# A change to a kernel

A Trainium2 kernel in Tile. Each change is traced through the code before it is run; then its result is given, and at the end why.

## The inputs

From the reference program:

~~~python
D_MODEL = 2048
BATCH = 1
SEQ = 256
DEPTH = 1
SSM_WIDTH = D_MODEL // 2
SSM_GROUP = 16
SSM_GROUPS = SSM_WIDTH // SSM_GROUP
SSM_STATE = 64
ATTN_WIDTH = D_MODEL - SSM_WIDTH
HEAD_DIM = 128
N_HEADS = ATTN_WIDTH // HEAD_DIM
DILATED_BRANCHES = ((128, 1), (512, 4), (2048, 16))
FFN_HIDDEN = ((8 * D_MODEL + 3 * 256 - 1) // (3 * 256)) * 256
IN_PROJ_WIDTH = SSM_WIDTH + 3 * ATTN_WIDTH
N_MOD = 6
DT_MIN = 1e-3
DT_MAX = 1e-1
NORM_EPS = 1e-6
MASK_VALUE = -1e30
CHUNK = 64
N_META = 16
D_MIX = D_MODEL
D_POOL = D_MIX // 2
POOL_WINDOWS = (2, 4, 8, 16)
N_POOL_GROUPS = len(POOL_WINDOWS)
POOL_GROUP = D_POOL // N_POOL_GROUPS
D_ATT = D_MIX - D_POOL
N_HEADS_2 = D_ATT // HEAD_DIM
D_IN = D_POOL + 3 * D_ATT + N_HEADS_2
D_FF = ((8 * D_MODEL // 3 + 255) // 256) * 256
Q_BLOCK = 128
EPS = 1e-6
_drawn_inputs = setup_inputs
def setup_inputs(seed=0):
    out = dict(first_inputs(seed))
    for name, value in second_inputs(seed + 1).items():
        if name != "x":
            out[name + "_2"] = value
    return out
def setup_inputs(seed=0):
    import zlib
    import numpy as np
    out = dict(_drawn_inputs(seed))
    spreads = {}
    factors = {'norm1_w': 8.0,
     'ssm_a_re': 64.0,
     'ssm_a_im': 64.0,
     'ssm_log_dt': 64.0,
     'ssm_b_re': 64.0,
     'ssm_b_im': 64.0,
     'ssm_c_re': 64.0,
     'ssm_c_im': 64.0,
     'q_norm_w': 8.0,
     'k_norm_w': 8.0,
     'norm2_w': 8.0,
     'ffn1_norm_2': 11.368,
     'q_norm_2': 128.667,
     'k_norm_2': 101.287,
     'ffn2_norm_2': 10.932,
     'mix_norm_2': 4.001,
     'b_forget_2': 33.024,
     'pool_scale_2': 8.0}
    for name, (base, spread) in spreads.items():
        noise = np.random.default_rng([zlib.crc32(name.encode()), seed]).standard_normal(out[name].shape)
        drawn = base * np.exp(spread * noise) if base else spread * noise
        out[name] = __import__('jax').numpy.asarray(drawn.astype(out[name].dtype))
    for name, factor in factors.items():
        out[name] = (out[name] * factor).astype(out[name].dtype)
    return out
~~~

## The kernel

This version passes the check below. Parts that the changes do not touch are left out, as marked.

~~~python
import math
from contextlib import ExitStack
import numpy as np
import concourse.bass as bass
import concourse.tile as tile
from concourse import mybir
F32 = mybir.dt.float32
F32R = mybir.dt.float32r
I32 = mybir.dt.int32
AF = mybir.ActivationFunctionType
ALU = mybir.AluOpType
AX = mybir.AxisListType
PSUM = bass.MemoryType.PSUM
P = 128
D = 2048
NK = D // P
S = 256
NM = 16
L = S + NM
FH = 5632
HEADS = 8
PAIRS = 32
# ... lines 23 to 31 left out
def const_table():
# ... lines 33 to 35 left out
    for col, t0, ns in ((0, 0, 128), (128, 128, 256)):
# ... lines 37 to 40 left out
        c[:, C_CNT + col:C_CNT + col + ns] = cnt
        c[:, C_DIST + col:C_DIST + col + ns] = np.where(cnt > 0, d, 1e32)
    c[:, C_MASK:C_MASK + 144] = np.where(np.arange(144)[None, :] <= t + NM, 0.0, -1e30)
    c[:, C_MASK + 144:C_MASK + 416] = np.where(np.arange(272)[None, :] <= t + NM + 128, 0.0, -1e30)
# ... lines 45 to 59 left out
class Net:
    def __init__(self, tc, a):
        self.tc, self.nc, self.a = tc, tc.nc, a
        self.items = []
        self.kt = 2
# ... lines 65 to 67 left out
        self.late, self.normed, self.adas, self.rank, self.evac = [], {}, {}, 0, 30
    def pool(self, name, bufs=1, psum=False, side=None):
        kw = dict(name=name, bufs=bufs)
        if psum:
            kw["space"] = PSUM
        if side:
            kw["side"] = side
        cm = self.tc.tile_pool(reuse_waits="tile", **kw)
        p = cm.__enter__()
        self.open[name] = cm
        return p
    def close(self, name):
        self.open.pop(name).__exit__(None, None, None)
    def do(self, fn):
        self.items.append((None, fn))
    def weight(self, src, *fns, raw=False):
        box = {}
        for i, fn in enumerate(fns):
            self.items.append(((src, raw, i, len(fns), box), fn))
    def collect(self, fn):
        old, self.items = self.items, []
        fn()
        new, self.items = self.items, old
        return new
    @staticmethod
    def weave(main, extra, a=0.0, b=1.0):
        n, m, out, j = len(main), len(extra), [], 0
        for i, it in enumerate(main):
            out.append(it)
            while j < m and (i + 1) / n >= a + (b - a) * (j + 1) / (m + 1):
                out.append(extra[j])
                j += 1
        return out + extra[j:]
    def fetch(self, src, raw, i, parts, box):
        _, x, y = src.shape
        if i == 0:
            if x * y > 1024 or self.half is None:
                t = self.rawp.tile([P, 2048], F32, tag="raw", name="raw")
# ... lines 106 to 111 left out
    def part(self, src, raw, i, parts, box):
        _, x, y = src.shape
        n = x // parts
        r = box["r"][:, i * n:(i + 1) * n]
        if raw:
            return r
        hl = self.hlp.tile([P, 2, 1024], F32R, tag="hl", name="hl")[:, :, :n * y].rearrange("p t (x y) -> p t x y", x=n)
        self.split(hl, r)
        return hl
    def look(self):
        spec = self.spec
        while self.near < len(spec) and (spec[self.near][1] or self.out <= 2) and self.near < self.holds[0]:
            while self.far < len(spec) and self.far <= self.near + 3:
                self.fetch(*spec[self.far])
                self.far += 1
            self.got[self.near] = self.part(*spec[self.near])
            self.out += not spec[self.near][1]
            self.near += 1
    def run(self):
        self.spec = [it[0] for it in self.items if it[0] not in (None, HOLD)]
        self.got, self.near, self.far, self.out, self.holds, at = {}, 0, 0, 0, [], 0
        for sp, fn in self.items:
            if sp == HOLD:
                self.holds.append(at + 1)
            at += sp not in (None, HOLD)
        self.holds.append(1 << 30)
        at = 0
        for sp, fn in self.items:
            if sp in (None, HOLD):
                if sp:
                    self.holds.pop(0)
                fn()
                continue
            self.look()
            self.out -= not sp[1]
            fn(self.got.pop(at))
            at += 1
            for q in self.pending:
                q[0] -= 0.2 if sp[1] else 1.0
            while any(q[0] <= 0 for q in self.pending):
                self.pending.pop(next(i for i, q in enumerate(self.pending) if q[0] <= 0))[1]()
        self.flush()
    def urgent(self, n, fn):
        def f(*args):
            if not n:
                return fn(*args)
            old, self.rank = self.rank, n
            with self.tc.high_priority(offset=n):
                fn(*args)
            self.rank = old
        return f
    def defer(self, n, fn):
        self.pending.append([n - 0.01, self.urgent(self.rank, fn)])
        return self.pending[-1]
    def force(self, task):
        for i, q in enumerate(self.pending):
            if q is task:
                self.pending.pop(i)[1]()
                return
    def flush(self):
        while self.pending:
            self.pending.pop(0)[1]()
# ... lines 174 to 178 left out
    def chunk(self, w, r0, c0, k0, k1, kk, xs, cols, done, st=None, stat="w", nc_=512):
        ka, kn = (0, kk) if isinstance(kk, int) else kk
        st = {} if st is None else st
        per = 512 // cols if cols <= 256 else 1
        nb = nc_ // P
        def bank(i):
            if i not in st:
                st[i] = self.psg.tile([P, 512], F32, tag="g", name="g")
            return st[i]
        def step(k, n):
            def fn(hl):
                if stat == "w":
                    for b in range(nb):
                        ps = bank(b // per)
                        o = ps[:, (b % per) * cols:(b % per + 1) * cols]
                        for i in range(n):
                            x = xs(k + i)
                            c = slice(b * P, (b + 1) * P)
                            self.mm3(o, hl[:, 0, i, c], hl[:, 1, i, c], x[:, 0], x[:, 1],
                                     k + i == ka and b % per == 0, k + i == kn - 1 and b % per == per - 1)
                        if k + n == kn and b % per == per - 1:
                            self.urgent(self.evac, done)(b // per, ps)
                else:
                    for t in range(2):
                        ps = bank(t)
                        c = slice(t * P, (t + 1) * P)
                        for i in range(n):
                            x = xs(k + i)
                            self.mm3(ps, x[:, 0, c], x[:, 1, c], hl[:, 0, i], hl[:, 1, i], k + i == ka, k + i == kn - 1)
                        if k + n == kn:
                            self.urgent(self.evac, done)(t, ps)
            return fn
        k = k0
        while k < k1:
            n = min(self.kt, k1 - k)
            src = w[r0 + k * P:r0 + (k + n) * P, c0:c0 + nc_].rearrange("(k p) n -> p k n", p=P)
            self.weight(src, *[step(k + i, min(2, n - i)) for i in range(0, n, 2)])
            k += n
        return st
    def split(self, hl, x):
        self.nc.scalar.activation(hl[:, 0], x, AF.Copy)
        self.nc.vector.tensor_tensor(hl[:, 1], x, hl[:, 0].bitcast(F32), op=ALU.subtract)
# ... lines 221 to 254 left out
    def setup(self):
# ... lines 256 to 261 left out
        self.adp = self.pool("ada")
        cst = self.cp.tile([P, C_N], F32, name="cst")
        crow = self.cp.tile([NK, P], F32, name="crow")
# ... lines 265 to 274 left out
        for t, x in ((self.ones, 1.0), (self.onesd, 1.0 / D), (self.onesh, 1.0 / P), (self.eps, EPS),
# ... lines 276 to 278 left out
        self.psa = self.pool("psa", 4, psum=True)
# ... lines 280 to 282 left out
        self.qkt = up.tile([P, 16, S], F32, name="qk1")
        self.x1 = self.pool("x1")
        self.hp = self.pool("res", side="right")
        self.h = self.hp.tile([P, NK, L], F32, name="h")
        self.sp = self.pool("ssm", side="right")
        tp = self.tp = self.pool("start", side="right")
        self.xt = []
        for t in range(2):
            x = tp.tile([P, D], F32, name=f"xt{t}")
            nc.sync.dma_start(x, a["x"][0, t * P:(t + 1) * P, :])
            self.xt.append(x)
        pc = self.psa.tile([P, 512], F32, tag="a", name="ps_c")
        nc.tensor.transpose(pc[:, :NK], crow, self.id[:NK, :NK])
        self.cs = self.vp.tile([P, 16, 63], F32, name="cs")
        nc.gpsimd.memset(self.cs, 0.0)
        s.activation(self.cs[:, :, 31], pc[:, :NK], AF.Silu)
        nc.scalar.dma_start(cst[:, P:], a["cst"][:, P:])
        self.xin = [None] * NK
        rows = tp.tile([P, P], F32, name="rows")
        nc.gpsimd.memset(rows, 0.0)
        at, col = 0, {}
        for n in ("norm1_w", "norm2_w", "ffn1_norm_2", "mix_norm_2", "ffn2_norm_2", "pool_scale_2", "ssm_d",
                  "q_norm_w", "k_norm_w", "q_norm_2", "k_norm_2"):
            x = a[n]
            x = x.rearrange("o (k p) -> (o k) p", p=P) if len(x.shape) == 2 else \
                x.rearrange("o (k b) c -> (o k) (b c)", b=8)
            m = x.shape[0]
            nc.scalar.dma_start(rows[at:at + m, :], x)
            col[n] = (at, at + m)
            at += m
        brow = tp.tile([96, P], F32, name="brow")
        nc.scalar.dma_start(brow, a["b_ada"].rearrange("o (k p) -> (o k) p", p=P))
        self.rows, self.brow, self.col = rows, brow, col
    def vectors(self):
        nc, v = self.nc, self.nc.vector
        rows, brow, col = self.rows, self.brow, self.col
# ... lines 319 to 323 left out
        V = lambda n: vec[:, col[n][0]:col[n][1]]
# ... lines 325 to 329 left out
        for i, (n, f) in enumerate((("q_norm_w", -0.5 * QS), ("k_norm_w", -0.5), ("q_norm_2", -0.5 * QS),
# ... lines 331 to 335 left out
    def x_norm(self, t):
        nc, tp = self.nc, self.tp
        s, v = nc.scalar, nc.vector
        if t == 0:
            self.rx = self.x1.tile([P, S], F32, name="rx")
        j = tp.tile([P, D], F32, tag="xj", name="xj")
        ss = tp.tile([P, 1], F32, tag="ss", bufs=2, name="ss")
        s.activation(j, self.xt[t], AF.Square, accum_out=ss)
        v.tensor_scalar(ss, ss, 1.0 / D, None, op0=ALU.mult)
        r = self.rsqrt(tp, ss, 1, EPS, f"x{t}")
        dg = tp.tile([P, P], F32, tag="dg", bufs=2, name="dg")
# ... lines 347 to 350 left out
    def x_turn(self, i):
        nc = self.nc
        ps = self.psa.tile([P, 512], F32, tag="a", name="ps_x")
        if i == 8:
            m = self.tp.tile([P, D], F32, tag="xj", name="meta")[:NM]
            nc.scalar.dma_start(m, self.a["meta_tokens_2"])
            self.meta = m
        elif i == 9:
            for k in range(NK):
                nc.tensor.transpose(ps[:, k * NM:(k + 1) * NM], self.meta[:, k * P:(k + 1) * P], self.id[:NM, :NM])
            nc.scalar.copy(self.h[:, :, :NM], ps[:, :NK * NM].rearrange("p (k t) -> p k t", k=NK))
            self.close("start")
        else:
# ... lines 364 to 366 left out
            nc.scalar.copy(self.h[:, k:k + 4, NM + t * P:NM + (t + 1) * P], ps.rearrange("p (a b) -> p a b", a=4))
    def ada_wide(self, c0, w=512):
        nc = self.nc
        st = {}
        n = 512 * self.kt // w
        def step(k):
            def fn(raw):
                for i in range(n):
                    r = raw[:, i, :]
                    if k + i == 0:
                        st["a"] = self.adp.tile([P, w], F32, tag="adw", bufs=1, name="ada_acc")
                        nc.vector.tensor_scalar(st["a"], r, self.cs[:, 0, 31:32], None, op0=ALU.mult)
                    else:
                        nc.vector.scalar_tensor_tensor(st["a"], r, self.cs[:, k + i, 31:32], st["a"], op0=ALU.mult,
                                                       op1=ALU.add)
                if k + n == NK:
                    self.defer(1, col)
            return fn
        def col():
            pc = self.psa.tile([P, 512], F32, tag="a", name="ps_adc")
            m, b = c0 // P, w // P
            for i in range(b):
                nc.tensor.matmul(pc[:, i:i + 1], st["a"][:, i * P:(i + 1) * P], self.ones[:, 0:1], start=True, stop=True)
            self.have |= set(range(m, m + b))
            nc.vector.tensor_tensor(self.mod[:, m:m + b], pc[:, 0:b], self.bada[:, m:m + b], op=ALU.add)
        wa = self.a["w_ada"][0]
        for k in range(0, NK, n):
            self.weight(wa[k * P:(k + n) * P, c0:c0 + w].rearrange("(k p) n -> p k n", p=P), step(k), raw=True)
    def ada_part(self, *c0, n=256):
        nc = self.nc
        st = {}
        R, B = len(c0), n // P
        m0, dm = c0[0] // P, (c0[-1] - c0[0]) // P // max(R - 1, 1)
        def step(r, k):
            def fn(raw):
                if r == k == 0:
                    st["a"] = self.psa.tile([P, 512], F32, tag="a", name="ps_ada")
                for j in range(4):
# ... lines 405 to 413 stand in the diff
            for b in range(B):
                nc.tensor.matmul(pc[:, b * R:(b + 1) * R], sb[:, b * P:(b + 1) * P], self.cst[:, C_SEL:C_SEL + R], start=True,
                                 stop=True)
            v = lambda t: t[:, m0:m0 + 16 * R].rearrange("p (r b) -> p r b", r=R)[:, :, :B] if dm == 16 else \
                t[:, m0:m0 + B * R].rearrange("p (r b) -> p r b", r=R)
            assert R == 1 or dm == 16 or dm == B
            for c in c0:
                self.have |= set(range(c // P, c // P + B))
            nc.vector.tensor_tensor(v(self.mod), pc[:, :B * R].rearrange("p (b r) -> p r b", r=R), v(self.bada), op=ALU.add)
        w = self.a["w_ada"][0]
        for r, c in enumerate(c0):
            for k in range(0, NK, 4):
                src = w[k * P:(k + 4) * P, c:c + n].rearrange("(k p) n -> p k n", p=P)
                self.weight(src, step(r, k), raw=True)
    def ssm_setup(self):
        nc, a = self.nc, self.a
        v, s = nc.vector, nc.scalar
        sp = self.sp
        tp = self.tp0
        raw = tp.tile([32, 3, P], F32, name="s_raw")
# ... lines 434 to 443 left out
        are, aim, ldt = prm[:, 0:32], prm[:, 32:64], prm[:, 64:96]
# ... lines 445 to 466 left out
        bre, bim = sp.tile([P, 32], F32, name="s_abr"), sp.tile([P, 32], F32, name="s_abi")
        mul(bre, mag, cs)
        mul(bim, mag, sn)
        self.r2 = sp.tile([P, 32], F32, name="s_r2")
# ... lines 471 to 489 left out
        self.fa = sp.tile([P, PAIRS, 8], F32, name="s_fa")
        self.fb = sp.tile([P, PAIRS, 16], F32, name="s_fb")
# ... lines 492 to 498 left out
    def ssm_load(self, nm):
        nc, a = self.nc, self.a
        if nm == "b_re":
            self.tp0 = self.pool("ssm0", side="right")
            self.comp, self.sw = {}, {}
        tp = self.tp0
        w = tp.tile([32, 2048], F32, tag="s_w", bufs=1, name="s_w")
        if nm[0] == "b":
            nc.scalar.dma_start(w, a["ssm_" + nm][0].rearrange("(i g) n c -> i (g n c)", g=2))
            wv = w.rearrange("p (m c) -> p c m", c=16)
        else:
            for g in range(2):
                nc.scalar.dma_start(w.rearrange("p (c g n) -> p c g n", g=2, c=16)[:, :, g],
                                    a["ssm_" + nm][0].rearrange("(i g) c n -> i g c n", g=2)[:, g])
            wv = w.rearrange("p (c m) -> p c m", c=16)
        self.sw[nm] = wv
    def ssm_turn(self, nm):
        nc, a, tp, comp, s = self.nc, self.a, self.tp0, self.comp, self.nc.scalar
        wv = self.sw.pop(nm)
        if True:
# ... lines 519 to 521 left out
            comp[nm] = tp.tile([P, 16, PAIRS], F32, name="s_" + nm)
            s.copy(comp[nm].rearrange("p a b -> p (a b)"), ps)
    def ssm_bc(self):
        sp, tp, v, comp = self.sp, self.tp0, self.nc.vector, self.comp
        bre, bim, zr, zi = self.bcz
        mul = lambda o, x, y: v.tensor_tensor(o, x, y, op=ALU.mult)
        B = self.B = sp.tile([P, 2, 2, 16, PAIRS], F32, name="s_B")
        C = self.C = sp.tile([P, 4, 16, PAIRS], F32, name="s_C")
# ... lines 530 to 543 left out
        cmul(B[:, 0, 1], B[:, 1, 1], zr, zi, comp["b_re"], comp["b_im"])
        cmul(B[:, 0, 0], B[:, 1, 0], bre, bim, B[:, 0, 1], B[:, 1, 1])
        cmul(C[:, 0], C[:, 1], bre, bim, comp["c_re"], comp["c_im"], neg=True)
        v.tensor_copy(C[:, 2], comp["c_re"])
        v.tensor_scalar(C[:, 3], comp["c_im"], -1.0, None, op0=ALU.mult)
        self.close("ssm0")
    def ssm_buffers(self):
        nc = self.nc
        sp = self.sj = self.pool("ssmj", side="right")
        self.hst = [sp.tile([P, 4, P + 1], F32, name=f"s_h{i}") for i in range(2)]
        for t in self.hst:
            nc.gpsimd.memset(t[:, :, 0:1], 0.0)
        self.zb = sp.tile([P, 2, 4, 2, 2, 16], F32, name="s_zb")
        self.zc = [sp.tile([P, 4, 4, 2, 16], F32, name=f"s_zc{i}") for i in range(2)]
        self.d0 = sp.tile([P, 4, P], F32, name="s_d0")
        self.us = sp.tile([P, 4, P], F32, name="s_us")
        for t in [self.zb, self.d0, self.us] + self.zc:
            nc.gpsimd.memset(t, 0.0)
    def ssm(self, j):
# ... lines 563 to 565 left out
        T = lambda n, sh, bufs=1: self.sj.tile(sh, F32, tag="j_" + n, bufs=bufs, name="j_" + n)
# ... lines 567 to 577 left out
        def s0():
            zb, zc = self.zb, self.zc[j % 2]
            for g in range(2):
                h = slice(64 * g, 64 * g + 64)
                for ri in range(2):
                    s.copy(zb[h, ri, :, :, g, :], self.B[h, ri, :, :, pr].rearrange("p l c i -> p i l c"))
                s.copy(zc[h, :, :, g, :], self.C[h, :, :, pr].rearrange("p x c i -> p x i c"))
# ... lines 585 to 593 left out
        def s1():
# ... lines 595 to 608 left out
            Z["k0"] = T("k0", [P, 4, 32], 2)
            v.tensor_tensor(Z["k0"], pk[:, None, :32].to_broadcast([P, 4, 32]),
                            self.cst[:, C_BM:C_BM + P].rearrange("p (i c) -> p i c", i=4), op=ALU.mult)
        def s2():
            W, us = Z["W"], self.us
            s.copy(self.d0[:, :, 1:], self.r2[:, pr, None].to_broadcast([P, 4, P - 1]))
            Sx = Z["S"] = []
            for ri in range(2):
# ... lines 617 to 620 left out
                Sx.append(ps.rearrange("p (i k) -> p i k", i=4))
# ... lines 622 to 626 left out
        def s3():
            t1, t2, t3 = Z["t"]
            Sx, sn, cs = Z["S"], Z["sn"], Z["cs"]
# ... lines 630 to 647 left out
        def s6():
            zc = self.zc[j % 2]
            py = self.psa.tile([P, 512], F32, tag="a", name="ps_y")
            mm(py[:, 0:P], Z["k0"].rearrange("p i c -> p (i c)"), u[:, 0, :], start=True, stop=False)
# ... lines 652 to 658 left out
            v.scalar_tensor_tensor(u.rearrange("p a b -> p (a b)"), u.rearrange("p a b -> p (a b)"), self.dskip[:, j:j + 1],
                                   py[:, :S], op0=ALU.mult, op1=ALU.add)
        return [self.urgent(0, f) for f in (load, s0, s1, s2, s3, s4, s5, s6)]
    def qk_norm(self, i):
        nc, tp = self.nc, self.ap
        s, v = nc.scalar, nc.vector
        for x in range(2):
            dst = self.qkt[:, 8 * x + 2 * i:8 * x + 2 * i + 2].rearrange("p a b -> p (a b)")
            sq = tp.tile([P, 512], F32, tag="qk_sq", bufs=2, name="qk_sq")
# ... lines 668 to 676 left out
            self.defer(1, rest)
            self.late.append(rest)
    def attn1(self, h):
# ... lines 680 to 685 left out
        T = lambda n, sh, bufs=2: tp.tile(sh, F32, tag="a1_" + n, bufs=bufs, name="a1_" + n)
# ... lines 687 to 694 left out
        for t, c in enumerate(halves):
            v.tensor_reduce(sm[:, t:t + 1], p[:, c], axis=AX.X, op=ALU.max, negate=True)
        for t, c in enumerate(halves):
            s.activation(p[:, c], p[:, c], AF.Exp, bias=sm[:, t:t + 1])
        for t, c in enumerate(halves):
# ... lines 700 to 702 left out
        for t, c in enumerate(halves):
            s.activation(p[:, c], p[:, c], AF.Copy, scale=sm[:, 4 + t:5 + t])
        pts = T("pt", [P, 384])
        def turn():
            pt = self.psa.tile([P, 512], F32, tag="a", name="ps_pt")
            for i, c in enumerate((0, 128, 256)):
                nc.tensor.transpose(pt[:, i * P:(i + 1) * P], p[:, c:c + P], self.id)
            s.copy(pts, pt[:, :384])
        def out():
# ... lines 712 to 715 left out
            self.split(self.att[h], po[:, :S])
        self.defer(2, turn)
        self.defer(3, out)
    def block1(self):
        nc, a = self.nc, self.a
        v, s = nc.vector, nc.scalar
        w_in = a["w_in"][0]
        qkt = self.qkt
        def xs(k):
            if not self.xin[k]:
                build_xin(k - k % 2, k - k % 2 + 2)()
# ... lines 727 to 741 left out
                s.copy(o, ps) if first else v.tensor_tensor(o, ps, o, op=ALU.add)
            return f
        def ev_qk(c, x, first):
            def f(b, ps):
                j = 8 * x + 4 * c + 2 * b
                o = qkt[:, j:j + 2].rearrange("p a b -> p (a b)")
                s.copy(o, ps) if first else v.tensor_tensor(o, ps, o, op=ALU.add)
            return f
        def build_xin(k0, k1):
            def f():
                if self.xin[k0]:
                    return
                self.force(self.adas[P * k0])
                n = k1 - k0
                g = self.vp.tile([P, 4], F32, tag="g1", bufs=2, name="g1")[:, :n]
                v.scalar_tensor_tensor(g, self.mod[:, 16 + k0:16 + k1], 1.0, self.norm1[:, k0:k1], op0=ALU.add, op1=ALU.mult)
                for k in range(k0, k1):
                    t = self.vp.tile([P, L], F32, tag="sq", bufs=2, name="h1")[:, :S]
                    v.scalar_tensor_tensor(t, self.h[:, k, NM:], g[:, k - k0:k - k0 + 1], self.rx, op0=ALU.mult, op1=ALU.mult)
                    x = self.xin[k] = self.x1.tile([P, 2, S], F32R, name=f"xin{k}")
# ... lines 762 to 798 stand in the diff
        bl = []
        w = C(lambda: ada_xin(0, 2, bl))
        self.items += self.weave(w, [D_(f) for f in pre], 0.1, 0.5)
        w = C(lambda: ada_xin(2, 4, bl))
        w = self.weave(w, [D_(lambda i=i: self.x_turn(i)) for i in range(2, 10)], 0.0, 0.9)
        self.items += self.weave(w, C(lambda: u_part(0, 0, 2)), 0.43, 0.85)
        ld, tn = (lambda n: lambda: self.ssm_load(n)), (lambda n: lambda: self.ssm_turn(n))
# ... lines 806 to 861 stand in the diff
                    j = 4 * n + 2 * b + i
                    assert gate + j in self.have
                    v.scalar_tensor_tensor(self.h[:, j, NM:], ps[:, i * S:(i + 1) * S], self.mod[:, gate + j:gate + j + 1],
                                           self.h[:, j, NM:], op0=ALU.mult, op1=ALU.add)
                    if then:
                        then(j)
            return f
        def ev_glu(c):
            def f(b, ps):
                t = self.yp.tile([P, 2, 2, P], F32, tag="sg", bufs=2, name="sg")
                tf = t.rearrange("p a b c -> p (a b c)")
                s.activation(tf, ps, AF.Sigmoid)
                j = 4 * c + 2 * b
                v.tensor_tensor(tf, tf, self.u[:, j:j + 2].rearrange("p a b c -> p (a b c)"), op=ALU.mult)
                for i in range(2):
                    d = self.act[j + i]
                    src = t[:, i].rearrange("p t k -> p k t")
                    o = lambda x: d[:, x].rearrange("p (k t) -> p k t", t=2)
                    s.copy(o(0), src)
                    v.tensor_tensor(o(1), src, o(0).bitcast(F32), op=ALU.subtract)
            return f
        def near(j):
# ... lines 884 to 905 stand in the diff
            self.g2 = self.vp.tile([P, NK], F32, name="g2")
            v.scalar_tensor_tensor(self.g2, self.mod[:, 64:80], 1.0, self.norm2, op0=ALU.add, op1=ALU.mult)
            self.close("yp")
            self.close("attn")
            self.close("u")
            self.close("ada")
            self.xp = self.pool("xp", side="left")
            self.fp = self.adp = self.pool("ffn", side="right")
            self.rb = self.rms(False, self.look)
            self.close("psa")
            self.close("psg")
            self.psg = self.pool("psg", 6, psum=True)
            self.psa = self.pool("psa", 2, psum=True)
            for k in range(0, 8, 2):
                build2(k)()
        def build2(k0):
            def f():
                for k in range(k0, k0 + 2):
                    t = self.fp.tile([P, S], F32, tag="h2", bufs=2, name="h2")
                    v.scalar_tensor_tensor(t, self.h[:, k, NM:], self.g2[:, k:k + 1], self.rb, op0=ALU.mult, op1=ALU.mult)
                    self.xin[k] = x = self.xp.tile([P, 2, L], F32R, tag="xin", bufs=NK, name="xin")
                    self.shifted(x[:, :, :S], t, self.mod[:, 48 + k:49 + k])
            return f
        self.items.append((HOLD, pre_ffn))
        self.kt = 4
        w = self.collect(lambda: self.ffn(a["w_ffn_gate"][0], a["w_ffn_up"][0], a["w_ffn_down"][0], S, None,
                                          ev_out_f=lambda n, half: ev_out(80, n, (lambda j: self.scaled(j, self.ffn1n, 0, L))
                                                                          if half else None)))
        for i in range(8, NK, 2)[::-1]:
            w.insert((i - 8) // 2 + 1, D_(build2(i)))
        g = 256 * 0
        self.items += C(lambda: [self.ada_part(5 * D + c) for c in range(0, g, 256)])
        wide = C(lambda: [self.ada_wide(5 * D + c, min(512, D - c)) for c in range(g, D, 512)])
        self.items += self.weave(w, wide, 0.15, 0.36)
    def square(self, j, t0, n):
        nc = self.nc
        h = self.h[:, j, t0:t0 + n]
        if j == 0:
            self.acc = self.vp.tile([P, L], F32, tag="acc", name="acc")[:, :n]
            nc.scalar.activation(self.acc, h, AF.Square)
            return
        sq = self.vp.tile([P, L], F32, tag="sq", bufs=2, name="sq")[:, :n]
        nc.scalar.activation(sq, h, AF.Square)
        nc.vector.tensor_tensor(self.acc, self.acc, sq, op=ALU.add)
    def rms(self, full=True, then=None):
        n = self.acc.shape[1]
# ... lines 952 to 956 left out
    def scaled(self, j, g, t0, n):
        nc = self.nc
        x = self.xin[j] = self.xp.tile([P, 2, L], F32R, tag="xin", bufs=NK, name="xin")
# ... lines 960 to 963 left out
        self.square(j, t0, n)
    def set_rb(self):
        def f():
            self.rb = self.rms()
        self.defer(2, f)
    def ffn(self, wg, wu, wd, n, scaled, ev_out_f, stat="w"):
        nc = self.nc
        v, s = nc.vector, nc.scalar
        per = 2 if n == S else 1
        xs = lambda k: self.xin[k][:, :, :n]
        hid = {}
        sg = {}
        def ev_gate(c):
            def f(b, ps):
                w = per * n
                t = self.fp.tile([P, w], F32, tag="sg%d" % per, bufs=6 // per, name="sg")
# ... lines 980 to 986 left out
        def ev_up(c):
            def f(b, ps):
                w = per * n
                t = sg.pop((c, b))
                if scaled:
                    r = self.fp.tile([P, w], F32, tag="up", bufs=2, name="up")
# ... lines 993 to 996 left out
                for i in range(per):
                    d = self.fp.tile([P, 2, L], F32R, tag="hid", bufs=24, name="hid")
                    self.split(d[:, :, :n], t[:, i * n:(i + 1) * n])
# ... lines 1000 to 1002 left out
        for half, nch in enumerate((6, 5)):
            k0 = 4 * c
            for _ in range(nch):
                self.chunk(wg, 0, 512 * c, 0, NK, NK, xs, n, ev_gate(c))
                self.chunk(wu, 0, 512 * c, 0, NK, NK, xs, n, ev_up(c))
                c += 1
            kn = 4 * nch
            for m in range(4):
                self.chunk(wd, k0 * P, 512 * m, 0, kn, kn, lambda k, k0=k0: hid[k0 + k][:, :, :n], n,
                           ev_out_f(m, half), stat=stat)
# ... lines 1013 to 1016 left out
    def block2(self):
# ... lines 1018 to 1028 left out
        def mix():
            self.flush()
            self.close("ffn")
            self.close("psa")
            self.close("psg")
            self.psg = self.pool("psg", 5, psum=True)
            self.psa = self.pool("psa", 3, psum=True)
            self.fp = self.pool("mix", side="right")
# ... lines 1037 to 1040 left out
        w_in = a["w_in_2"][0]
        xs = lambda k: self.xin[k]
        xq = lambda k: self.xin[k][:, :, NM:]
        st = {}
        def f_load():
            fw = self.fp.tile([P, NK, 8], F32, name="fw")
            nc.scalar.dma_start(fw, w_in[:, 4096:4104].rearrange("(k p) n -> p k n", p=P))
# ... lines 1048 to 1051 left out
            fr = st["fr"] = self.fp.tile([P, 2, NK, P], F32R, tag="A", name="fr")
# ... lines 1053 to 1056 left out
        def f_gate():
            fr = st["fr"]
            ps = self.psa.tile([P, 512], F32, tag="a", name="ps_f")
            for k in range(NK):
                x = self.xin[k]
                self.mm3(ps[:, :L], fr[:, 0, k], fr[:, 1, k], x[:, 0], x[:, 1], k == 0, k == NK - 1)
            tt = self.fp.tile([P, 8, L], F32, tag="B", name="f_t")
# ... lines 1064 to 1089 left out
            self.att = self.fp.tile([P, 8, 2, S], F32R, tag="A", name="att")
            self.att = [self.att[:, i] for i in range(8)]
            self.p2 = self.fp.tile([P, 8, L], F32, tag="B", name="p2")
        def ev_qk2(kind, c):
            n = S if kind == "q" else L
            per = 2 if kind == "q" else 1
            wcol = 2 if kind == "q" else 3
            def f(b, ps):
                w = n * per
                d = self.fp.tile([P, w], F32, tag=kind + "2", bufs=4 if kind == "q" else 8, name="qk2")
                rb = self.rb[:, None, NM:].to_broadcast([P, 2, S]) if kind == "q" else self.rb
                v.tensor_tensor(self.v2(d, per), self.v2(ps[:, :w], per), rb, op=ALU.mult)
                sq = self.fp.tile([P, 512], F32, tag="sq2", bufs=2, name="sq2")[:, :w]
# ... lines 1103 to 1108 left out
                self.defer(1 + b * 0.5, rest)
# ... lines 1110 to 1112 left out
        def ev_v2(c):
            def f(b, ps):
                t = self.fp.tile([P, L], F32, tag="vf", bufs=3, name="vf")
                v.tensor_tensor(t, ps[:, :L], self.rb, op=ALU.mult)
                def rest():
                    pt = self.psa.tile([P, 512], F32, tag="a", name="ps_vt")
                    nc.tensor.transpose(pt[:, 0:128], t[:, NM:NM + P], self.id)
                    nc.tensor.transpose(pt[:, 128:256], t[:, NM + P:], self.id)
                    nc.tensor.transpose(pt[0:NM, 256:384], t[:, 0:NM], self.id)
                    vt = self.fp.tile([P, 3, P], F32, tag="vt", bufs=8, name="vt")
                    s.copy(vt[:, 0:2].rearrange("p a b -> p (a b)"), pt[:, 0:256])
                    s.copy(vt[0:NM, 2], pt[0:NM, 256:384])
                    self.vt2[4 * c + b] = vt
                self.defer(1 + b * 0.5, rest)
# ... lines 1127 to 1131 left out
        for c in range(2):
            self.chunk(w_in, 0, 2048 + 512 * c, 0, NK, NK, xs, L, ev_qk2("k", c))
            if c == 0:
                self.do(f_gate)
            self.chunk(w_in, 0, 3072 + 512 * c, 0, NK, NK, xs, L, ev_v2(c))
            self.chunk(w_in, 0, 1024 + 512 * c, 0, NK, NK, xq, S, ev_qk2("q", c))
            if c == 0:
                m0 = len(self.items)
        m1 = len(self.items)
        for c in range(2):
            self.chunk(w_in, 0, 512 * c, 0, NK, NK, xs, L, ev_p(c))
        m2 = len(self.items)
        ins = [(m0 + 1 + (m1 - m0 - 1) * i // 4, i) for i in range(4)]
        ins += [(m1 + 1 + (m2 - m1 - 1) * i // 4, 4 + i) for i in range(4)]
        for p, i in sorted(ins, reverse=True):
            self.items.insert(p, (None, lambda i=i: self.attn2(i)))
        def ev_add(n, last):
            def f(b, ps):
                for i in range(2):
                    j = 4 * n + 2 * b + i
                    v.tensor_tensor(self.h[:, j, NM:], self.h[:, j, NM:], ps[:, i * S:(i + 1) * S], op=ALU.add)
                    if last:
                        self.scaled(j, self.ffn2n, NM, S)
            return f
        def new_xp():
            self.flush()
            self.close("mix")
            self.xp = self.pool("xp", side="right")
        for n in range(4):
            self.chunk(a["w_out_2"][0], 1024, 512 * n, 0, 8, 8, lambda k: self.att[k], S, ev_add(n, 0))
# ... lines 1162 to 1164 left out
        def pool_step(g0):
            def fn(hl):
                for g in range(g0, g0 + 2):
                    ps = self.psg.tile([P, 512], F32, tag="g", name="g")
                    for b in range(2):
                        for k in range(2):
# ... lines 1171 to 1173 left out
                            self.mm3(ps[:, b * S:(b + 1) * S], hl[:, 0, kk, c], hl[:, 1, kk, c], x[:, 0], x[:, 1],
                                     k == 0 and b == 0, k == 1 and b == 1)
                    for b in range(2):
# ... lines 1177 to 1179 left out
                        s.activation(d[:, 0], ps[:, b * S:(b + 1) * S], AF.Copy, scale=sc)
                        v.scalar_tensor_tensor(d[:, 1], ps[:, b * S:(b + 1) * S], sc, d[:, 0].bitcast(F32), op0=ALU.mult,
# ... lines 1182 to 1184 left out
        for n in range(4):
            self.chunk(a["w_out_2"][0], 0, 512 * n, 0, 8, 8, lambda k: self.act[k], S, ev_add(n, 1))
            if n == 0:
                self.items.insert(-2, (None, new_xp))
        def pre():
            self.flush()
            self.close("win")
            self.close("psa")
            self.close("psg")
            self.psg = self.pool("psg", 6, psum=True)
            self.psa = self.pool("psa", 2, psum=True)
            self.fp = self.pool("ffn2", side="right")
            self.set_rb()
            self.res = [self.fp.tile([P, D], F32, name=f"res{t}") for t in range(2)]
            def turn(t, k):
                ps = self.psa.tile([P, 512], F32, tag="a", name="ps_r")
                for i in range(4):
                    nc.tensor.transpose(ps[:, i * P:(i + 1) * P], self.h[:, k + i, NM + t * P:NM + (t + 1) * P], self.id)
                s.copy(self.res[t][:, k * P:(k + 4) * P], ps)
            for i in range(8):
                self.defer(10 + 3 * i, lambda i=i: turn(i // 4, 4 * (i % 4)))
# ... lines 1206 to 1214 left out
        self.ffn(a["ffn2_w_gate_2"][0], a["ffn2_w_up_2"][0], a["ffn2_w_down_2"][0], S, True, ev_fin, stat="x")
    def attn2(self, h):
# ... lines 1217 to 1219 left out
        T = lambda n, sh, bufs=2: tp.tile(sh, F32, tag="a2_" + n, bufs=bufs, name="a2_" + n)
# ... lines 1221 to 1223 left out
        for t, (c0, c1) in enumerate(parts):
# ... lines 1225 to 1230 left out
        for t, (c0, c1) in enumerate(parts):
            v.tensor_reduce(sm[:, t:t + 1], p[:, c0:c1], axis=AX.X, op=ALU.max, negate=True)
        for t, (c0, c1) in enumerate(parts):
            s.activation(p[:, c0:c1], p[:, c0:c1], AF.Exp, bias=sm[:, t:t + 1], accum_out=sm[:, 2 + t:3 + t])
        v.reciprocal(sm[:, 4:6], sm[:, 2:4])
        for t, (c0, c1) in enumerate(parts):
# ... lines 1237 to 1301 left out
~~~

## The check

Each version is built for the chip and then run in the instruction-level simulator with its race detector on. The run must end, and the outputs must be finite and agree with the reference within bounds. A version can fail by a data race, a semaphore race, a deadlock, NaN or inf, wrong values, a read of memory that it has not written, or a refusal by the build. The simulator fills memory that was never written with NaN and refuses most reads of bytes that still belong to an earlier tile. Tile gives a tile its slot at its first write; tiles of one tag take their slots in the order in which the code first writes them, while other ready work may be reordered; a deadlock over slots is found when the kernel is built.

## Change 1, to the kernel above

~~~diff
--- before.py
+++ after.py
@@ -405,9 +405,11 @@
                     nc.tensor.matmul(st["a"][32 * j:32 * j + 32, :n], self.cs[:, k + j, 31 - r:63 - r], raw[:, j, :],
                                      start=r == k == 0, stop=r == R - 1 and k == 12, tile_position=(0, 32 * j))
                 if r == R - 1 and k == 12:
-                    sb = self.adp.tile([P, 256], F32, tag="ada", bufs=1, name="ada_sb")
+                    sb = self.adp.tile([P, 512], F32, tag="ada", bufs=1, name="ada_sb")
                     nc.scalar.copy(sb[:, :n], st["a"][:, :n])
-                    self.adas[c0[0]] = self.defer(0.3, self.urgent(0, lambda: col(sb)))
+                    task = self.defer(0.3, self.urgent(0, lambda: col(sb)))
+                    for b in range(B):
+                        self.adas[c0[0] + b * P] = task
             return fn
         def col(sb):
             pc = self.psa.tile([P, 512], F32, tag="a", name="ps_adc")
@@ -762,37 +764,29 @@
                     self.shifted(x, t, self.mod[:, k:k + 1])
             return self.urgent(0, f)
         D_ = lambda f: (None, f)
-        cuts = ((0, 4), (4, 8), (8, NK))
+        cuts = ((0, 4), (4, 8), (8, 12), (12, NK))
         def u_part(g, k0, k1, st=[{}, {}]):
             for c in range(2):
                 self.chunk(w_in, 0, 512 * c, k0, k1, cuts[g], xs, S, ev_u(c, g == 0), st[c])
                 if k1 == cuts[g][1]:
                     st[c] = {}
-        nc_ = (2, 2, 6)
         def vqk_part(g):
             ch = [(3072, lambda x: ev_v(0, x), "x"), (3584, lambda x: ev_v(1, x), "x")]
             for c in range(2):
                 for x in range(2):
                     ch.append((1024 + 1024 * x + 512 * c, lambda y, c=c, x=x: ev_qk(c, x, y), "w"))
-            for i, (c0, ev, st_) in enumerate(ch):
-                if i >= nc_[g]:
-                    continue
-                k0 = cuts[g][0]
-                if g == 2 and i >= nc_[1]:
-                    k0 = cuts[1][0]
-                if g and i >= nc_[0]:
-                    k0 = 0
-                self.chunk(w_in, 0, c0, k0, cuts[g][1], (k0, cuts[g][1]), xs, S, ev(k0 == 0), stat=st_)
+            for c0, ev, st_ in ch:
+                self.chunk(w_in, 0, c0, *cuts[g], cuts[g], xs, S, ev(g == 0), stat=st_)
         def ada(m, c0, c1, wide=0):
             for c in range(m * D + c0, m * D + c1, 512):
-                self.ada_wide(c) if wide else self.ada_part(c, c + 256)
-        def ada_xin(k0, k1, builds):
-            for k in range(k0, k1, 2):
+                self.ada_wide(c) if wide else self.ada_part(c, n=512)
+        def ada_xin(k0, k1, builds, n=2):
+            for k in range(k0, k1, n):
                 at = len(self.items)
-                self.ada_part(P * k, D + P * k)
-                if builds:
-                    self.items.insert(at + 4, D_(builds.pop()))
-                builds.append(build_xin(k, k + 2))
+                self.ada_part(P * k, D + P * k, n=P * n)
+                for b in builds:
+                    self.items.insert(at + 4, D_(b))
+                builds[:] = [build_xin(i, i + 2) for i in range(k, k + n, 2)]
             return builds
         C = self.collect
         pre = [self.vectors] + [f for i in range(2) for f in (lambda i=i: self.x_turn(i), lambda i=i: self.x_norm(i))]
@@ -806,56 +800,27 @@
         no = lambda: None
         t = [ld("b_re"), self.ssm_setup, tn("b_re"), ld("b_im"), no, tn("b_im"), ld("c_re"), no, tn("c_re"), ld("c_im"), no,
              tn("c_im"), self.ssm_bc]
-        w = C(lambda: (u_part(0, 2, cuts[0][1]), vqk_part(0)))
-        w1 = self.weave(w, C(lambda: ada_xin(4, 8, bl)), 0.06, 1)
-        w = C(lambda: (u_part(1, *cuts[1]), vqk_part(1)))
-        w2 = self.weave(w, C(lambda: ada_xin(8, 16, bl)), 0, 0.95)
-        self.items += self.weave(w1 + w2, [D_(f) for f in t], 0.08, 0.74)
-        kinds = [[i for i, x in enumerate("101000010001") if x == y] for y in "01"]
-        kinds = [C(lambda: [ada(2 + i // 4, 512 * (i % 4), 512 * (i % 4) + 512, y) for i in kinds[y]]) for y in range(2)]
-        more = self.weave(kinds[0], kinds[1], 0.3, 1)
-        nm = [2, 48, 30, 0]
-        nm = [sum(nm[:i]) for i in range(5)]
-        part = lambda i: more[nm[i]:nm[i + 1]] if i < 4 else more[nm[4]:]
-        w = self.weave(C(lambda: u_part(2, *cuts[2])), part(0))
+        self.kt = 4
+        w0 = []
+        for g in range(3):
+            w = C(lambda: (u_part(g, 2 if g == 0 else cuts[g][0], cuts[g][1]), vqk_part(g)))
+            w0 += self.weave(w, C(lambda: ada_xin(4 * g + 4, 4 * g + 8, bl, 4)), 0.02, 0.9)
+        self.items += self.weave(w0, [D_(f) for f in t], 0.05, 0.6)
+        gates = C(lambda: ada(2, 0, D))
+        more = C(lambda: (ada(3, 0, D), ada(4, 0, 1024)))
+        more = more[:16] + self.weave(more[16:], C(lambda: ada(4, 1024, D, 1)))
         J = [self.ssm(j) for j in range(8)]
-        w = w[:1] + [D_(bl.pop())] + w[1:]
+        w = C(lambda: u_part(3, *cuts[3]))
+        w = w[:1] + [D_(b) for b in bl] + w[1:]
         self.items += self.weave(w, [D_(f) for f in (self.ssm_buffers, J[0][1], J[0][2])], 0, 0.1)
         self.do(J[0][0])
-        w = self.weave(C(lambda: vqk_part(2)), part(1))
-        stages = []
-        for j in range(8):
-            stages.append(J[j][3])
-            if j:
-                stages.append(J[j - 1][7])
-            if j < 7:
-                stages += [lambda j=j: (J[j + 1][0](), J[j + 1][1]()), J[j][4], J[j + 1][2]]
-            else:
-                stages.append(J[j][4])
-            stages += J[j][5:7]
-        stages.append(J[7][7])
-        tail = D_(stages[-1])
-        w = self.weave(w, [D_(f) for f in stages[:-1]] + [tail], 0.1, 0.92)
-        def gelu():
-            self.flush()
-            self.close("ssmj")
-            self.close("ssm")
-            self.yp = self.pool("yp", side="right")
-            y = [self.yp.tile([P, 2, S], F32R, name=f"yg{i}") for i in range(8)]
-            self.yg = y
-            for i in range(0, 8, 4):
-                uu = self.u[:, i:i + 4].rearrange("p a b c -> p (a b c)")
-                s.activation(uu, uu, AF.Gelu_apprx_tanh)
-            for i in range(8):
-                self.split(y[i], self.u[:, i].rearrange("p a b -> p (a b)"))
-        w.insert(max(len(w) - 1, w.index(tail) + 1), D_(gelu))
+        w = C(lambda: vqk_part(3))
+        self.kt = 2
         def mid():
             self.flush()
             self.close("x1")
             self.ap = self.pool("attn")
-            self.act = [self.ap.tile([P, 2, S], F32R, name=f"act{i}") for i in range(16)]
-            self.att = self.act[8:]
-        self.items += w + [D_(mid)]
+            self.att = [self.ap.tile([P, 2, S], F32R, name=f"att{i}") for i in range(8)]
         def ev_out(gate, n, then=None):
             def f(b, ps):
                 for i in range(2):
@@ -884,22 +849,47 @@
             if j == 9:
                 s.activation(self.spare, self.h[:, j, NM:NM + 1], AF.Abs_reciprocal_sqrt, scale=0.0, bias=self.eps)
                 v.tensor_scalar(self.eps, self.spare, EPS, None, op0=ALU.min)
-        def third():
+        def glu_out():
             for c in range(2):
                 self.chunk(a["ssm_w_glu"][0], 0, 512 * c, 0, 8, 8, lambda k: self.yg[k], S, ev_glu(c))
             for n in range(4):
-                self.chunk(a["w_out"][0], 0, 512 * n, 0, 8, 8, lambda k: self.act[k], S, ev_out(32, n))
-        def fourth():
+                self.chunk(a["w_out"][0], 0, 512 * n, 0, 8, 8, lambda k: self.act[k], S,
+                           ev_out(32, n, lambda j: (self.square(j, NM, S), near(j))))
+        def att_out():
             for n in range(4):
-                self.chunk(a["w_out"][0], 1024, 512 * n, 0, 8, 8, lambda k: self.att[k], S,
-                           ev_out(32, n, lambda j: (self.square(j, NM, S), near(j))))
+                self.chunk(a["w_out"][0], 1024, 512 * n, 0, 8, 8, lambda k: self.att[k], S, ev_out(32, n))
+        stages = []
+        for j in range(8):
+            stages.append(J[j][3])
+            if j:
+                stages.append(J[j - 1][7])
+            if j < 7:
+                stages += [lambda j=j: (J[j + 1][0](), J[j + 1][1]()), J[j][4], J[j + 1][2]]
+            else:
+                stages.append(J[j][4])
+            stages += J[j][5:7]
+        stages.append(J[7][7])
+        def gelu():
+            self.flush()
+            self.close("ssmj")
+            self.close("ssm")
+            self.yp = self.adp = self.pool("yp", side="right")
+            self.act = [self.yp.tile([P, 2, S], F32R, name=f"act{i}") for i in range(8)]
+            y = [self.yp.tile([P, 2, S], F32R, name=f"yg{i}") for i in range(8)]
+            self.yg = y
+            for i in range(0, 8, 4):
+                uu = self.u[:, i:i + 4].rearrange("p a b c -> p (a b c)")
+                s.activation(uu, uu, AF.Gelu_apprx_tanh)
+            for i in range(8):
+                self.split(y[i], self.u[:, i].rearrange("p a b -> p (a b)"))
         at = [D_(self.urgent(60, lambda i=i: self.qk_norm(i))) for i in range(4)]
         hd = [D_(self.urgent(60, lambda i=i: self.attn1(i))) for i in range(8)]
         at = [at[0], at[1], hd[0], hd[1], at[2], hd[2], hd[3], at[3], hd[4], hd[5], hd[6], hd[7]]
-        w = self.weave(C(third), at, 0, 0.81)
-        w = self.weave(w, part(2))
-        w += self.weave(C(fourth), part(4), 0.15, 1)
-        self.items += w
+        w = self.weave(w, gates[:10]) + [D_(mid)]
+        w += self.weave(gates[10:] + more[:8], at)
+        w += self.weave(C(att_out), more[8:16])
+        self.items += self.weave(w, [D_(f) for f in stages] + [D_(gelu)], 0.02, 0.97)
+        self.items += self.weave(C(glu_out), more[16:], 0, 0.9)
         def pre_ffn():
             self.flush()
             assert self.have >= set(range(48, 80))
~~~

### Trace

1. The diff, hunk by hunk.
   - `ada_part`: `ada_sb` grows from [P,256] to [P,512], and one task is stored in `adas` under B keys.
   - `cuts` become four groups of four. `vqk_part` runs every chunk in every group. `ada` uses one column run of n=512, and `ada_xin` takes n and inserts several builds.
   - Front schedule: `kt` is 4, there are three woven groups, and `gates` and `more` are made from raw items. The `stages` and `gelu` move later, and `mid` allocates only `att`.
   - The tail: `glu_out` and `att_out` swap order, `act` moves into `yp`, and `adp` becomes `yp`. Attention is woven with `gates[10:] + more[:8]`.

2. Is a 512-wide `ada_part` legal? The raw source is 4·512 = 2048 elements, which exactly fits `raw` [P,2048]. The moving operand is 512 fp32 columns. The Trainium skill's PSUM page allows a matmul output of one 2 KiB bank, which is 512 fp32, so it fits. `col` makes B=4 matmuls of R columns, at most 8 columns. With R=2, `dm` is 16 and `m0` is at most 12, so the view ends at column 44. With R=1 the second branch takes four columns. The shapes agree.

3. Do the `adas` keys match their readers? `build_xin(6,8)` forces `adas[768]`. `ada_part(512, 2560, n=512)` stores 512, 640, 768 and 896, all the same task. If it has already run, `force` finds nothing and returns, and `mod` has been written by then. Every `ada_xin` of group g is placed before group g+1 because `weave` appends the leftovers. Builds (12,14) and (14,16) enter after `w[:1]`, whose `xs(12)` calls the builder itself. Every key exists before its use.

4. Do the partial sums begin and end properly? Each `vqk_part(g)` passes `cuts[g]` as both range and (ka, kn), so start is at 4g and stop at 4g+3. `ev(g == 0)` copies in the first group and the later groups add. `u_part(0,0,2)` leaves `st[c]` open, and `u_part(0,2,4)` ends it. The K range 0 to 16 is covered once.

5. Are the modulation columns ready? `gates` is 4 parts × 4 raw items = 16 and fills 32..47. Its last task starts at 0.29. Its own item and the next raw item lower it by 0.4, so it runs inside `more[:8]`, before `att_out`. `more` has 16 + 8 + 8 = 32 items and fills 48..79 before `pre_ffn`. The asserts hold.

6. Who owns `act`, `yg` and `att` now? `gelu` creates `act` and `yg` in `yp`, after closing `ssmj` and `ssm`. It is the last extra of the weave, and `glu_out` is appended after that weave. `mid` creates `att` before the attention items. The tile handles therefore exist; whether their bytes are written in time is the next question.

7. Are all `att` tiles written, in code order, before `att_out` reads them? The write is `self.split(self.att[h], po[:, :S])` inside `out`, issued through `self.defer(3, out)`. A pending task starts at 2.99 and falls by `0.2 if sp[1] else 1.0`, only after an item with a weight. Items with `None` take the `continue` and lower nothing.

8. The main list here is `gates[10:] + more[:8]`, 6 + 8 = 14 items, all raw. The extras are 12. Extra j goes in once (i+1)/14 ≥ (j+1)/13.
   - `attn1(0)` is j=2: threshold 3/13 = 0.231, so it follows main item 4.
   - `attn1(1)` is j=3: 4/13 = 0.308, after main item 5.
   - `attn1(4)` is j=8: 9/13 = 0.692, after main item 10.
   - `attn1(7)` is j=11: 12/13 = 0.923, after main item 13.

9. Run the counters. For head 0, items 5 to 14 are ten raw items: 2.99 − 2.0 = 0.99, so `out(0)` is still pending. Its `turn` goes 1.99 − 2.0 = −0.01 and runs only at item 14, after all eight heads. For head 1, nine items leave `out` at 1.19. The next weight item is the first of `C(att_out)`, because `weave` puts `main[0]` before any extra. With `kt` 2 it calls `xs(0)` and `xs(1)`, so its matmuls name `att[0]` and `att[1]`. The decrement comes after `fn`. Both reads are emitted before any write to those tiles.

10. Does a flush close this? The weave with `stages` inserts only `None` items. Of these only `gelu` shows a flush, and as the last extra it falls near 0.95 of a 73-item list (12+10+1+26+24), about item 70, while `att_out` begins at item 50. `mid` flushed before the attention. `lambda k: self.att[k]` forces nothing. Parts of `attn1` and the ssm stages are not printed; the verdict does not lean on them. In the old order, `third` offered non-raw weights that each took off 1.0, and those are gone here.

11. Does the same delay endanger slots? All eight heads come before the first `turn`, so eight `p` tiles await their transposes, while the helper `T` defaults to bufs=2. If the scores use `psa`, later score tiles could hold all four `psa` slots ahead of `ps_pt`, a slot cycle at build. The lines that allocate `p` and the scores are left out, so this remains possible and not shown.

12. Remaining places. By item 4 of `att_out`, head 7's `out` has run: 2.79 − 1 − 1 − 0.2 − 1 < 0 after item 3, so that head is in time. The early heads fail because their reads come first. SBUF: `att` takes 16 KiB where `x1` held about 33 KiB; the temporaries are left out, so no total can be formed. `adw` with one buffer is served between wides by at least one non-raw weight, which takes off 1.0.

13. Weighing: the early read of `att[0]` and `att[1]` follows from printed counters on every schedule, since no ordering can make an earlier-traced read wait for a later-traced write. The slot cycle is the second candidate and might be reported first by the build. The forecast is a failure by reading `att` bytes that have not been written.

Verdict before the run: it reads memory that it has not written, or goes out of bounds (chance of passing: 6 in 100).

### Result

The version deadlocked.

~~~text
DeadlockException: Deadlock detected!
Tile a1_p_3249 (needed by I-3250, InstTensorScalarPtr from kernel.py::694) is waiting for a slot of tag 'a1_p' (without tag= or offset=, a tile's tag is its name) of pool 'attn' (bufs=2); all of that tag's slots are held by a1_p_3123, a1_p_3165.
Tile j_sn_3890 (needed by I-3892, InstTensorTensor from kernel.py::588) is waiting for a slot of tag 'j_sn' (without tag= or offset=, a tile's tag is its name) of pool 'ssmj' (bufs=2); all of that tag's slots are held by j_sn_3336, j_sn_3552.
Tile ps_adc_3415 (needed by I-3416, InstMatmult from kernel.py::417) is waiting for a slot of tag 'a' of pool 'psa' (bufs=4); all of that tag's slots are held by ps_ada_3410, ps_sc_3246, ps_sc_3283, ps_sc_3376.
Tile ada_sb_3564 (needed by I-3565, InstTensorCopy from kernel.py::409) is waiting for a slot of tag 'ada' of pool 'ada' (bufs=1); all of that tag's slots are held by ada_sb_3356.
Tile hl_3772 (needed by I-3773, InstActivation from kernel.py::219) is waiting for a slot of tag 'hl' (without tag= or offset=, a tile's tag is its name) of pool 'hl' (bufs=3); all of that tag's slots are held by hl_3005, hl_3646, hl_3716.
Tile raw_3714 (needed by I-3715, InstDMACopy from kernel.py::110) is waiting for a slot of tag 'raw' (without tag= or offset=, a tile's tag is its name) of pool 'raw' (bufs=4); all of that tag's slots are held by raw_2810, raw_2914, raw_3003, raw_3649.
If the tiles on a line above must be live at the same time, raise bufs= for their tag or give some of them another tag.
  line 1288, in kernel: with tile.TileContext(nc) as tc:
~~~

## Trying a fix

Step 11 found it: `a1_p_3249` finds both buffers held by `a1_p_3123` and `a1_p_3165`, whose `turn` calls come too late, while `ps_sc_3246`, `ps_sc_3283` and `ps_sc_3376` hold three of four `psa` slots. Delays in `qk_norm` and `attn1` must suit raw items, each worth 0.2.

~~~diff
--- before.py
+++ after.py
@@ -677,5 +677,5 @@
                 y = self.rsqrt(tp, pm, 512, EPS, "qk", full=False)
                 v.scalar_tensor_tensor(dst, dst, self.qk[:, x:x + 1], y, op0=ALU.mult, op1=ALU.mult)
-            self.defer(1, rest)
+            self.defer(0.2, rest)
             self.late.append(rest)
     def attn1(self, h):
@@ -717,6 +717,6 @@
             mm(po[:, 128:256], self.v1[:, 1, e], pts[:, 256:384], start=False, stop=True)
             self.split(self.att[h], po[:, :S])
-        self.defer(2, turn)
-        self.defer(3, out)
+        self.defer(0.4, turn)
+        self.defer(0.6, out)
     def block1(self):
         nc, a = self.nc, self.a
~~~

`rest`, `turn` and `out` now run one, two and three raw items after they are deferred, so at most two `p` tiles are live. Heads 0 to 5 finish by item 14; heads 6 and 7 finish after the first `att_out` item, which reads only `att[0]` and `att[1]`. The risk is `psa`: two ssm sums and `ps_ada` leave one of four slots, which short-lived tiles must share. Left-out lines and SBUF totals also remain uncertain. Chance of passing: 73 in 100.

The patched version passed the check.

The pass confirms that the shortened delays for `rest`, `turn` and `out` break the slot cycle. It does not show the `qk_norm` hunk to be necessary, since neither hunk was tested alone and the patched version was not run on a chip. The patch cures the fault and keeps the change's schedule. It gives up distance, counted in items, between a head and its `turn` and `out`. The weave of attention with `gates[10:] + more[:8]` and the line `q[0] -= 0.2 if sp[1] else 1.0` are other printed places where the delays could be mended.

## Why change 1 failed

The rule that decides the case is stated with the check: tiles of one tag are first written in the order in which the code writes them. So the `ps_pt` that would free a `p` tile cannot pass the later heads' score tiles, which stand before it under the same `psa` tag. In the earlier kernel, `third` wove attention with non-raw weights. Each took off 1.0, so the delays of 2 and 3 ended within a few items.

On a chip. The build stops while the instructions are being ordered, so no program exists and nothing reaches a chip.

The trace in hindsight. Step 11 reached the place: "eight `p` tiles await their transposes, while the helper `T` defaults to bufs=2", with four `psa` slots. It left this as "possible and not shown", and step 13 put the early `att` read first.

That ranking was the error. A slot deadlock is found at build, while an early read like that of `att[0]` and `att[1]`, whose write comes later in the code, needs a program to run. Step 9 already put `turn(0)` at item 14, after all eight heads, and step 8's rule puts head 2 (j=5, threshold 6/13) after item 7, a third `p` before any release. `T`'s default and `self.pool("psa", 4, psum=True)` are printed. Step 5 counted only when `col` runs, for the asserts; it did not count `ps_ada` and `ps_adc` among the users of the four `psa` slots, nor the single `ada_sb` slot in SBUF that the next part must wait for.

The early read of `att[0]` and `att[1]` follows from printed counters but was not run. The patched version does not have it: `out(0)` comes at item 7, `out(1)` at item 8, and `out(7)` after the first `att_out` weight item, before `att[7]` is read.

To carry over. When work that counts down deferred releases is woven with other items, recount how many tiles of each tag are first written before the first deferred reader is emitted, and compare that with `bufs`. An excess alone is only a wait; it is a deadlock when that reader itself needs a slot that stands behind, or is held by, tiles waiting for its release, as `ps_pt` did in `psa`. Rank a slot cycle found at build ahead of faults that need a run.
